# A change to a kernel

A Trainium2 kernel in raw Bass. Each change is traced through the code before it is run; then its result is given, and at the end why.

## The inputs

From the reference program:

~~~python
D_MODEL = 2048
BATCH = 1
SEQ = 512
DEPTH = 1
DEC_BATCH = 1
DEC_SEQ = 64
PAST_LEN = 256
CHUNK = 64
N_META = 16
EPS = 1e-6
MLSTM_H = 8
MLSTM_DH = 128
MLSTM_W = MLSTM_H * MLSTM_DH
HGRN_H = 4
HGRN_DK = 128
HGRN_DV = 128
HGRN_W = HGRN_H * HGRN_DV
RWKV_H = 8
RWKV_DH = 64
RWKV_W = RWKV_H * RWKV_DH
RWKV_RANK_W = 64
RWKV_RANK_A = 64
RWKV_GN_EPS = 64e-5
N_BRANCH = 3
A_SIZES = (MLSTM_W, MLSTM_W, MLSTM_W, MLSTM_H, MLSTM_H, MLSTM_W, MLSTM_W)
B_SIZES = (HGRN_H * HGRN_DK, HGRN_H * HGRN_DK, HGRN_W, HGRN_W)
C_SIZES = (RWKV_W, RWKV_W, RWKV_W, RWKV_RANK_W, RWKV_RANK_A, RWKV_W)
G_SIZES = (D_MODEL,) * N_BRANCH
A_COLS = sum(A_SIZES)
B_COLS = sum(B_SIZES)
C_COLS = sum(C_SIZES)
G_COLS = sum(G_SIZES)
N_IN = A_COLS + B_COLS + C_COLS + G_COLS
kernel_name = 'hybrid_mlstm_hgrn2_rwkv7_stream_step'
~~~

The reference program's inputs, by name, type and shape:

~~~text
x_prompt: float32 [1, 512, 2048]
x_sample: float32 [1, 64, 2048]
state_mlstm_C: float32 [1, 1, 8, 128, 128]
state_mlstm_n: float32 [1, 1, 8, 128]
state_mlstm_m: float32 [1, 1, 8]
state_hgrn_S: float32 [1, 1, 4, 128, 128]
state_rwkv_S: float32 [1, 1, 8, 64, 64]
cache_rwkv_shift: float32 [1, 1, 1, 2176]
meta_tokens: float32 [16, 2048]
norm_pre: float32 [1, 2048]
norm_post: float32 [1, 2048]
w_in: float32 [1, 2048, 15504]
mlstm_b_i: float32 [1, 8]
mlstm_b_f: float32 [1, 8]
mlstm_norm: float32 [1, 1024]
hgrn_lb_logits: float32 [1, 512]
hgrn_norm: float32 [1, 512]
rwkv_mu: float32 [1, 2176]
rwkv_w0: float32 [1, 512]
rwkv_w_up: float32 [1, 64, 512]
rwkv_a0: float32 [1, 512]
rwkv_a_up: float32 [1, 64, 512]
rwkv_k_k: float32 [1, 512]
rwkv_k_a: float32 [1, 512]
rwkv_r_k: float32 [1, 512]
rwkv_gn_g: float32 [1, 512]
rwkv_gn_b: float32 [1, 512]
w_proj_a: float32 [1, 1024, 2048]
w_proj_b: float32 [1, 512, 2048]
w_proj_c: float32 [1, 512, 2048]
w_out: float32 [1, 2048, 2048]
~~~

## The kernel

This version passes the check below. Parts that the changes do not touch are left out, as marked.

~~~python
from contextlib import ExitStack
import numpy as np
import concourse.bass as bass
from concourse import mybir
F32 = mybir.dt.float32
F32R = mybir.dt.float32r
ALU = mybir.AluOpType
ACT = mybir.ActivationFunctionType
AX = mybir.AxisListType
P = 128
D = 2048
KT = D // P
NS, NM, NP = 64, 16, 512
T = NS + NM + NP
# ... lines 15 to 150 left out
    def __add__(self, c):
        n = self.n
        return n.i * (n.per // 2 * self.k) + ((n.base + n.j) // 2 * self.k + c)
class Steps:
    def __init__(self, sem, names):
        self.sem, self.names, self.next = sem, names.split(), 0
        assert len(set(self.names)) == len(self.names)
    def after(self, i, step):
        return self.sem, i * len(self.names) + (self.names.index(step) + 1)
    def done(self, instruction, step):
        assert self.names[self.next % len(self.names)] == step, step
        self.next += 1
        return instruction.then_inc(self.sem, 1)
STEPS = {
    "setup_vector": """
        ones rows_clear i f f_size log_f b g m_max m m_ends ends low_mixed_step low_mixed low_1 low_2
        low_tanh scalar_args head_vectors""",
    "setup_scalar": """
        f_exp f_log m_rows low_exp low_last rows ends scalars""",
    "setup_tensor": """
        rows_turned ends_everywhere""",
    "setup_pool": """
        zeros cleared mlstm_cleared""",
    "mlstm_vector": """
        scalars n0 v_rows v_weighted decay_args probs state1 state2 state3 state4 states inside
        num den_size stats den den_inv aggr den_inv2 h_var h_scale h_unit n_out y""",
    "mlstm_scalar": """
        k_rows decays state_out""",
    "mlstm_tensor": """
        k_turned v_turned scores updates inside carried h_turned states_turned""",
    "mlstm_pool": """
        masked h_mean h_rstd""",
# ... lines 183 to 191 stand in the diff
        y_squares y_squares_hi y_log y_rstd state_out""",
    "rwkv_tensor": """
        ranks kk_lengths kk_turned bE_turned kE_turned bu_ uk_ yb_ yk_ turned0 au1 du1 v_turned turned1 au2 du2 turned2 au3
        du3 bonus_sums turned3 au4 du4 turned4 au5 du5 uk_v turned5 au6 du6 solved u_carried0 y_part0 state_part0 u_carried1 state_part1 y_part1
# ... lines 196 to 202 stand in the diff
        scaled4 args5 scaled5 args6 masked3 masked4 scaled6 masked5 masked6 state1 state2 state3 state4
        states z1 z2 gate o_unit y""",
    "hgrn_scalar": """
        soft log_f decay_exp end_exp exp0 exp1 exp2 k_rows exp3 exp4 exp5 v_rows exp6 o_sum0 o_sum1
        o_sum2 o_sum3 o_sum4""",
    "hgrn_pool": """
        o_mean o_rstd""",
    "hgrn_tensor": """
        pairs7 pairs0 k_turned pairs1 pairs2 pairs3 pairs4 v_turned pairs5 pairs6 updates outputs
        o_turned""",
    "row_hi": """
        a11 a12 s2 a22 s1 s3 s4""",
    "row_lo": """
        a11 a12 s2 a22 s1 s3 s4""",
    "row_sums": """
        s1 s2 s3 s4""",
    "row_products": """
        p1 p2 p6 p4 p5 p7 p3""",
    "row_copies": """
        p1""",
    "row_adds": """
        c11 u2 u5 u3 c22 c21 c12""",
    "row_sigmoids": """
        z o""",
    "row_gates": """
        silu both y""",
    "corner_sums": """
        b22 b22_12 t3 t2_part b21 t2 t4""",
    "corner_hi": """
        t3 t2 t4""",
    "corner_early_lo": """
        t3 t2""",
# ... lines 235 to 271 left out
def build(nc, x_all, w_stream, full_in, masks_in, vecs_in, low_in, c0_in, hgrn_s0, rwkv_s0, norm_post,
          y_prompt, y_sample, c_p, n_p, m_p, hs_p, rs_p, sh_p, c_s, n_s, m_s, hs_s, rs_s, sh_s):
    ctx = ExitStack()
    with ctx:
# ... lines 276 to 335 left out
        def halves(bank, n=HALF):
# ... lines 337 to 424 left out
        cz, cvv, bon, rh = (cv(T) for _ in range(4))
# ... lines 426 to 448 left out
        UU = cv(640, 10, 64)
# ... lines 450 to 457 left out
        ysb = UU[:, :, :].rearrange("p a b -> p (a b)")[:, 0:T]
# ... lines 459 to 467 left out
        yc, ysq, yv = cv(T), cv(T), cv(T)
        y_at = (x1_sums + 1280 + 1) // 2 * 2
        y_hi_r, y_lo_r = (tsum[:, a:a + T] for a in (y_at, y_at + T))
        bon_hi_r, bon_lo_r = tsum[:, 0:T], tsum[:, 2 * T:3 * T]
# ... lines 472 to 534 left out
        A_ = {k: steps(k) for k in ("mlstm_vector", "mlstm_scalar", "mlstm_tensor", "mlstm_pool")}
        C_ = {k: steps(k) for k in ("rwkv_vector", "rwkv_scalar", "rwkv_tensor", "rwkv_pool")}
        B_ = {k: steps(k) for k in ("hgrn_vector", "hgrn_scalar", "hgrn_tensor", "hgrn_pool")}
# ... lines 538 to 546 left out
        P_ = {k: steps(k) for k in ("merge_vector", "merge_scalar", "merge_tensor")}
# ... lines 548 to 781 left out
        def _(pe):
# ... lines 783 to 864 left out
            def turn_setup():
                pt, vt, at = S0["setup_tensor"], S0["setup_vector"], S0["setup_scalar"]
# ... lines 867 to 870 left out
            def setup_ends():
                pt, vt = S0["setup_tensor"], S0["setup_vector"]
                pe.wait_ge(*vt.after(0, "ends"))
                pt.done(mm(brb[:, 0:56], ones8[:, :], ME[0:8, :, :].rearrange("p a b -> p (a b)"), start=True, stop=True), "ends_everywhere")
            pt, vt, at, gt = (A_[k] for k in ("mlstm_tensor", "mlstm_vector", "mlstm_scalar", "mlstm_pool"))
            def turn_kv(N, i, last=None):
# ... lines 877 to 879 left out
                pe.wait_ge(*vt.after(i, "scalars"))
# ... lines 881 to 888 left out
            def scores(i, q_tile):
                pe.wait_ge(*at.after(i, "k_rows"))
                pe.wait_ge(*vt.after(i, "v_rows"))
# ... lines 892 to 896 left out
            def values(i):
                pe.wait_ge(*vt.after(i, "decay_args"))
                pe.wait_ge(*vt.after(i, "v_weighted"))
# ... lines 900 to 906 left out
                pe.wait_ge(*vt.after(i, "probs"))
# ... lines 908 to 911 left out
            def carried(i):
                pe.wait_ge(*vt.after(i, "states"))
# ... lines 914 to 917 left out
            def turn_h(i):
                pe.wait_ge(*vt.after(i, "h_unit"))
# ... lines 920 to 942 left out
            def turn_n():
                pe.wait_ge(*vt.after(NH_A - 1, "y"))
# ... lines 945 to 990 left out
                pe.wait_ge(*R_["copies"].after(p, "p1"))
                row_product(p, "p3", "s4", corner(KHI, THI))
            pe.wait_ge(*added(N_PAIRS - 1, "c21"))
            pt, vt, at, gt = (C_[k] for k in ("rwkv_tensor", "rwkv_vector", "rwkv_scalar", "rwkv_pool"))
            for i in range(NP_C):
                def N(j, i=i):
                    return C_N + C_RUN * i + j
                def ranks():
                    pe.wait_ge(ranks_in, 16 * i + 16)
                    if i:
                        pe.wait_ge(*at.after(i - 1, "state_out"))
                    else:
                        pe.wait_ge(states_out, 16 * (2 * NH_A + 2))
                    pe.wait_ge(*R_["adds"].after(N_PAIRS - 1, "c12"))
                    for h in range(2):
                        for m, bank in enumerate(br):
                            r = slice(64 * m, 64 * m + 64)
                            last = mm(bank[:, 512 * h:512 * h + HALF], low_w[r, :], low[r, HALF * h:HALF * h + HALF], start=True, stop=True)
                    pt.done(last, "ranks")
                def head_sums(bank, hi, lo, step=None):
                    for h in range(2):
                        tok = slice(HALF * h, HALF * h + HALF)
                        mm(bank[:, 512 * h:512 * h + HALF], blocks_r[:, :], hi[:, tok], start=True, stop=False)
                        last = mm(bank[:, 512 * h:512 * h + HALF], blocks_r[:, :], lo[:, tok], start=False, stop=True)
                    if step:
                        pt.done(last, step)
                def lengths():
                    pe.wait_ge(*at.after(i, "kk_squares"))
                    for h in range(2):
                        last = mm(bra[:, 512 * h:512 * h + HALF], blocks, ctmp[:, HALF * h:HALF * h + HALF], start=True, stop=True)
                    pt.done(last, "kk_lengths")
# ... lines 1022 to 1028 stand in the diff
                halves64 = [slice(0, 64), slice(64, 128)]
                late = [(h, c) for h in range(2) for c in range(1, NCH)]
                def span(c):
                    return slice(START[c], START[c] + P)
                def turn_to_rows(src, bank, step, ready):
                    pe.wait_ge(*vt.after(i, ready))
                    for c in range(NCH):
                        last = turn(bank[:, P * c:P * c + P], src[:, span(c)], ident)
                    pt.done(last, step)
                def pairs(lhs, rhs, step, free):
                    pe.wait_ge(*vt.after(i, "rh" if step == "yb_" else "kh"))
                    for f in free:
                        pe.wait_ge(*f)
                    for c in range(NCH):
                        for r, bank in zip(halves64, br):
                            last = mm(bank[:, P * c:P * c + P], lhs[r, span(c)], rhs[r, span(c)], start=True, stop=True)
                    pt.done(last, step)
                UNITS = [(2 * j + m, m) for j in range(5) for m in range(2)] + [(2 * j + m, 1 - m) for j in range(5) for m in range(2)]
                QUARTERS = [(2 * j + m, m ^ across) for j in range(5) for across in range(2) for m in range(2)]
                def place(q, m, crossed):
                    half, n = (q % 2, 5 * m + q // 2) if crossed else (m, q)
                    return halves64[half], n
                def a_d(lv, crossed):
                    for q, m in QUARTERS if crossed else UNITS:
                        r, (to, n) = halves64[m], place(q, m, crossed)
                        first = DD1[r, q, :].rearrange("p (b two w) -> p b two w", two=2, w=1 << lv)[:, :, 0, :]
                        last = mm(bra[to, JOIN_AT + 32 * n:JOIN_AT + 32 * n + 32], AT[r, q, r], first, start=True, stop=True)
                    pt.done(last, f"au{lv}")
                def d_a_d(lv, crossed):
                    for q, m in QUARTERS if crossed else UNITS:
                        r, (at_, n) = halves64[m], place(q, m, crossed)
                        d = DDP[at_, q // 2, r] if crossed else EE0[r, q, :]
# ... lines 1061 to 1063 left out
                def level_a_d(lv):
                    if lv == 1:
                        pe.wait_ge(*at.after(i, "t0"))
                    elif lv == LEVELS - 1:
                        pe.wait_ge(*vt.after(i, "w1"))
                        turn_squares(DD1, lv - 1)
                    else:
                        pe.wait_ge(*vt.after(i, "state0" if lv == 4 else f"inv{lv - 1}"))
# ... lines 1072 to 1081 left out
                def level_d_a_d(lv):
                    pe.wait_ge(*vt.after(i, f"low{lv}"))
# ... lines 1084 to 1099 left out
                def turn_first():
                    pe.wait_ge(*vt.after(i, "inv0"))
                    turn_squares(EE0, 0)
                def w1():
                    pe.wait_ge(*vt.after(i, "inv5"))
# ... lines 1105 to 1109 left out
                def solved():
                    pe.wait_ge(*vt.after(i, "inv6"))
# ... lines 1112 to 1118 left out
                def from_state(c):
                    pe.wait_ge(*vt.after(i, "tv" if c == 0 else f"state{c}"))
                    if c == 0:
                        pe.wait_ge(*at.after(i, "tk"))
                    n = LEN[c]
                    pt.done(mm(bra[0:n, 0:P], TKT[:, c, 0:n], DIAG[c % 2], start=True, stop=True), f"u_carried{c}")
                def to_state(c):
                    ut = utok.rearrange("p a b -> p (a b)")
                    heads = [slice(0, 64), slice(64, 128)]
                    def end_state():
                        L = LEN[c]
                        for key, o in ((c, 768), (5, 256)) if c == 0 else ((c, 768),):
                            for r in heads:
                                mm(bra[r, o:o + 64], bET[0:L, key, r], ut[0:L, r], start=True, stop=False)
                            for r in heads:
                                last = mm(bra[r, o:o + 64], kET[0:L, key, r], vT[0:L, c, r], start=False, stop=True)
                        pt.done(last, f"state_part{c}")
                    def output():
                        L, n = LEN[c], (NS if c == 0 else P)
                        for h, r in enumerate(heads):
                            mm(brb[r, 640 * h:640 * h + L], vT[0:L, c, r], KM[0:L, 5 * h + c, 0:L], start=True, stop=False)
                        for h, r in enumerate(heads):
                            mm(brb[r, 640 * h:640 * h + L], ut[0:L, r], BM[0:L, 5 * h + c, 0:L], start=False, stop=False)
                        for h, r in enumerate(heads):
                            last = mm(brb[r, 640 * h:640 * h + n], DIAG[c % 2][:, r], rh[:, START[c]:START[c] + n], start=False, stop=True)
                        pt.done(last, f"y_part{c}")
                    pe.wait_ge(*vt.after(i, f"u{c}"))
                    if c == 0:
                        output()
                        end_state()
                    else:
                        end_state()
# ... lines 1151 to 1160 stand in the diff
                    pt.done(turn(bra[:, 0:P], RST_END[:, :, :].rearrange("p a b -> p (a b)"), ident), "states_turned")
                product(N(0), {0: [lambda: pe.wait_ge(corner_hi, 1), lambda: pe.wait_ge(corner_lo, 1)], 15: [ranks]}, order=[*range(KH, KT), *range(KH)])
                product(N(1), {9: [lengths]})
                def turned_again(ready, src, bank, step, when):
                    pe.wait_ge(*at.after(i, ready))
                    turn_to_rows(src, bank, step, when)
                plan = [
                    (2, lambda: turn_to_rows(kkh, bra, "kk_turned", "kkh")),
                    (4, lambda: turn_to_rows(bE, brb, "bE_turned", "bE")),
                    (5, lambda: turned_again("kk_rows", kE, bra, "kE_turned", "kE")),
                ]
                free = (at.after(i, "bE_rows"), at.after(i, "kE_rows"))
                for block, name, lhs, rhs in ((7, "bu", bh, kkh), (10, "uk", kh, kkh), (13, "yb", bh, rh), (16, "yk", kh, rh)):
                    plan.append((block, lambda name=name, lhs=lhs, rhs=rhs, free=free: pairs(lhs, rhs, f"{name}_", free)))
                    free = (vt.after(i, name + "1"),)
                plan.append((19, turn_first))
                for lv, first, second in ((1, 22, 24), (2, 26, 27), (3, 29, 30), (4, 34, 35), (5, 37, 38), (6, 41, 44)):
                    plan.append((first, lambda lv=lv: level_a_d(lv)))
                    plan.append((second, lambda lv=lv: level_d_a_d(lv)))
                    if lv == 1:
                        plan.append((second, lambda: turn_to_rows(cvv, brb, "v_turned", "v")))
                plan += [(31, bonus), (39, w1), (46, solved)]
                block = 48
                for c in range(NCH):
                    plan += [(block, lambda c=c: from_state(c)), (block + 1, lambda c=c: to_state(c))]
                    block += 2
                plan += [(block + 2, means), (block + 5, turn_states), (block + 6, variances)]
                products([N(2), N(3), N(4), N(5)], plan, cols=[FULL_COLS, FULL_COLS, EVEN_COLS, EVEN_COLS])
            pt, vt, at = (B_[k] for k in ("hgrn_tensor", "hgrn_vector", "hgrn_scalar"))
            for i in range(NH_B):
                def N(j, i=i):
                    return B_N + B_RUN * i + j
# ... lines 1193 to 1203 left out
                def level_pairs(lv):
                    pe.wait_ge(*vt.after(i, f"scaled{lv}"))
# ... lines 1206 to 1213 left out
                def same_token():
                    pe.wait_ge(*vt.after(i, "k"))
# ... lines 1216 to 1218 left out
                def two_levels(lv):
                    if lv < 0:
                        same_token()
                    else:
                        pe.wait_ge(*vt.after(i, "masked0" if lv == 1 else f"scaled{lv + 1}"))
# ... lines 1224 to 1232 left out
                def outputs():
                    pe.wait_ge(*vt.after(i, "states"))
# ... lines 1235 to 1240 left out
                def turn_o():
                    pe.wait_ge(*vt.after(i, "o_unit"))
# ... lines 1243 to 1246 left out
                def turn_k():
                    pe.wait_ge(*vt.after(i, "khat"))
# ... lines 1249 to 1261 left out
            pt, vt, at = P_["merge_tensor"], P_["merge_vector"], P_["merge_scalar"]
            banks3 = [acc[0], acc[1], bra]
            RANGES = [range(0, 8), range(8, 12), range(12, 16)]
            def merge_pair(i):
                first = isinstance(i, int)
                for j in range(2):
# ... lines 1268 to 1270 left out
                    for b in range(3):
                        if j:
                            pe.wait_ge(*vt.after(i, f"part{b}_0"))
                        elif b == 2 and first:
                            pe.wait_ge(*B_["hgrn_vector"].after(NH_B - 1, "y"))
                        elif b == 2:
                            pe.wait_ge(*vt.after(i, "part0_0"))
# ... lines 1278 to 1294 left out
                pe.wait_ge(*vt.after(i, "part1_1"))
# ... lines 1296 to 1328 left out
        def _(act):
# ... lines 1330 to 1398 left out
            G, V, S, Q = (A_[k] for k in ("mlstm_tensor", "mlstm_vector", "mlstm_scalar", "mlstm_pool"))
# ... lines 1400 to 1526 left out
            G, V, S, Q = (C_[k] for k in ("rwkv_tensor", "rwkv_vector", "rwkv_scalar", "rwkv_pool"))
# ... lines 1528 to 1530 left out
            with looped(act, 0, NP_C) as i:
                def N(j):
                    return Num(C_N, C_RUN, i, j)
# ... lines 1534 to 1571 left out
                S.done(f(bon_hi_r, bon, ACT.Copy), "bonus_hi")
# ... lines 1573 to 1600 left out
                act.wait_ge(*Q.after(i, "square_zeros"))
# ... lines 1602 to 1604 left out
                for c in range(NCH):
                    act.wait_ge(*G.after(i, f"y_part{c}"))
                    for h in range(2):
                        r = slice(64 * h, 64 * h + 64)
                        last = f(ysb[r, START[c]:START[c] + LEN[c]], brb[r, 640 * h:640 * h + LEN[c]], ACT.Copy)
# ... lines 1610 to 1614 left out
                    elif c == NCH - 1:
                        act.wait_ge(*S.after(i, "out4"))
                        S.done(f(y_hi_r, ysb, ACT.Copy), "y_rows_hi")
                act.wait_ge(*V.after(i, "y_centred"))
                S.done(f(ysq, yc, ACT.Square), "y_squares")
                S.done(f(y_hi_r, yc, ACT.Square), "y_squares_hi")
# ... lines 1621 to 1629 left out
            G, V, S = (B_[k] for k in ("hgrn_tensor", "hgrn_vector", "hgrn_scalar"))
# ... lines 1631 to 1639 left out
                def N(j):
                    return B_N + B_RUN * i + j
# ... lines 1642 to 1704 left out
            G, V, S = P_["merge_tensor"], P_["merge_vector"], P_["merge_scalar"]
# ... lines 1706 to 1758 left out
        def _(dve):
            v = nc.vector
            def split_lo(m):
                s = SLOT_OF(m)
                dve.wait_ge(hi_done, m + 1)
                v.tensor_tensor(wlo[:, s, :], wraw[:, s, :], whi[:, s, :].bitcast(F32), ALU.subtract).then_inc(lo_done, 1)
# ... lines 1765 to 1797 left out
            split_lo(2)
# ... lines 1799 to 1827 left out
            split_lo(A_AT + 1)
# ... lines 1829 to 1848 left out
            G, V, S, Q = (A_[k] for k in ("mlstm_tensor", "mlstm_vector", "mlstm_scalar", "mlstm_pool"))
            dve.wait_ge(*S0["setup_pool"].after(0, "mlstm_cleared"))
            split_lo(A_AT + 2)
            def head(N, i, stores=None):
                def own(step):
                    dve.wait_ge(*V.after(i, step))
# ... lines 1855 to 1857 left out
                split_lo(N(3))
# ... lines 1859 to 1872 left out
                split_lo(N(4))
                dve.wait_ge(*G.after(i, "scores"))
                dve.wait_ge(*Q.after(i, "masked"))
# ... lines 1876 to 1891 left out
                split_lo(N(5))
# ... lines 1893 to 1919 left out
                dve.wait_ge(*Q.after(i, "h_rstd"))
# ... lines 1921 to 1947 left out
                def own(step):
                    dve.wait_ge(*S.after(c, step))
# ... lines 1950 to 2020 left out
            split_lo(G_AT + 3)
            corners(0)
            corners(1)
            split_lo(G_AT + 4)
            corners(2)
            split_lo(G_AT + 5)
# ... lines 2027 to 2042 left out
            for p in range(N_PAIRS):
# ... lines 2044 to 2064 left out
                if not top:
                    row_lo(p + 1, "a11")
                dve.wait_ge(*R_["adds"].after(p, "u2"))
                sum_row(p, "p5", u5_row, u2_row, "u5")
                if p and out_gates(p) is None and out_gates(p - 1) is not None:
                    gated(out_gates(p - 1))
                if top:
                    split_lo(C_N)
                else:
                    two_sums(p + 1)
                    third_sum(p + 1)
                sum_row(p, "p7", u3_row, u2_row, "u3")
                if not top:
                    row_lo(p + 1, "a12")
                dve.wait_ge(*R_["adds"].after(p, "u3"))
                dve.wait_ge(gates_out[1], 16 * (PLAIN // 2 + pairs_before(p, True)))
                if p >= 2:
                    dve.wait_ge(y_gated, 16 * pairs_before(p, False))
                sum_row(p, "p5", gbuf[1][:, TH:KEPT], u3_row, "c22")
                sum_row(p, "p4", gbuf[1][:, 0:TH], u3_row, "c21")
                if out_gates(p) is not None:
                    silu(out_gates(p))
                if top:
                    dve.wait_ge(corner_back[1], 16)
                    v.tensor_copy(xl[:, KLO, THI], saved[1]).then_inc(corner_lo, 1)
                sum_row(p, "p3", gbuf[0][:, TH:KEPT], u5_row, "c12")
            G, V, S, Q = (C_[k] for k in ("rwkv_tensor", "rwkv_vector", "rwkv_scalar", "rwkv_pool"))
            with looped(dve, 0, NP_C) as i:
                def N(j):
                    return Num(C_N, C_RUN, i, j)
                def own(step):
                    dve.wait_ge(*V.after(i, step))
# ... lines 2097 to 2103 stand in the diff
                v.tensor_scalar(pv[:, 16:18], pv[:, W0:A0 + 1], -1.0, None, ALU.mult)
                v.tensor_scalar(pv[:, KA1:KA1 + 1], pv[:, K_A:K_A + 1], -1.0, 1.0, ALU.mult, ALU.add)
                v.tensor_copy(PB[0][:, 0:1], pv[:, CACHE + 1:CACHE + 2])
# ... lines 2107 to 2112 stand in the diff
                own("ranks1")
                V.done(v.reciprocal(LL, LL), "decay")
                own("decay")
                V.done(v.tensor_scalar(cb, LL, -float(np.exp(-0.5)), None, ALU.mult), "log_decay")
                own("log_decay")
                V.done(v.tensor_tensor_scan(LL, mask("carry"), cb, 0.0, ALU.mult, ALU.add), "log_sums")
                own("log_sums")
                tt(kkh, LL, cb, ALU.subtract)
                tt(kE[:, 0:NS], LL[:, NS - 1:NS].to_broadcast([P, NS]), LL[:, 0:NS], ALU.subtract)
                tt(kE[:, NS:C0], LL[:, C0 - 1:C0].to_broadcast([P, NM]), LL[:, NS:C0], ALU.subtract)
                tt(kE[:, C0:T].rearrange("p (c n) -> p c n", c=4), LL[:, C0 + P - 1:T:P].unsqueeze(2).to_broadcast([P, 4, P]),
                   LL[:, C0:T].rearrange("p (c n) -> p c n", c=4), ALU.subtract, "log_decay_sums")
                own("streams_apart")
                dve.wait_ge(evac_done, N(0) + 1)
                dve.wait_ge(states_out, i * 64 + 16 * (2 * NH_A + 2))
                mixed(ck, PB[0], DD, pv[:, MU + 1:MU + 2], V, i, "k")
                own("k")
                V.done(v.tensor_scalar(kk, ck, pv[:, K_K:K_K + 1], None, ALU.mult), "kk_raw")
                V.done(v.reciprocal(ca, ca), "a")
                dve.wait_ge(*G.after(i, "kk_lengths"))
                V.done(v.tensor_scalar(split2(ctmp), halves(bra), 1e-24, None, ALU.max), "kk_floor")
                split_lo(N(2))
                own("a")
                V.done(v.tensor_scalar(cb, ca, pv[:, K_A:K_A + 1], pv[:, KA1:KA1 + 1], ALU.mult, ALU.add), "k_factor")
                own("k_factor")
                tt(ck, ck, cb, ALU.mult, "k_new")
                dve.wait_ge(*S.after(i, "kk_rsqrt"))
                v.tensor_copy(PB[0][:, 0:1], pv[:, CACHE + 2:CACHE + 3])
                tt(kk, kk, ctmp, ALU.mult, "kk")
                own("kk")
                dve.wait_ge(*S.after(i, "decay_exps"))
                tt(kkh, kkh, kk, ALU.mult, "kkh")
                tt(cb, kk, ca, ALU.mult, "b")
                own("b")
                tt(bE, kE, cb, ALU.mult, "bE")
                own("bE")
                tt(kE, kE, ck, ALU.mult, "kE")
                tt(bh, kh, cb, ALU.mult, "bh")
                own("bh")
                tt(kh, kh, ck, ALU.mult, "kh")
# ... lines 2153 to 2159 left out
                tt(rh, rh, cr, ALU.mult, "rh")
                V.done(v.scalar_tensor_tensor(out=bon, in0=cr, scalar=pv[:, R_K:R_K + 1], in1=ck, op0=ALU.mult, op1=ALU.mult), "bonus_terms")
                halves64 = [slice(0, 64), slice(64, 128)]
                def masked(dst, h, name, bank, after, step):
                    m = masks[:, CONST_AT[name][0]:CONST_AT[name][0] + 5 * P]
                    dve.wait_ge(*G.after(i, after))
                    tt(dst[:, 5 * h:5 * h + 5, :].rearrange("p a b -> p (a b)"), bank[:, 0:5 * P], m, ALU.mult, step)
                parts_of = bra[:, JOIN_AT:JOIN_AT + 320].rearrange("p (q n) -> p q n", q=10)
                def lower_parts(lv):
# ... lines 2169 to 2171 left out
                    if lv < LEVELS - 1:
                        last = tt(UU[:, :, 0:32], parts_of, masks[:, at:at + 32].unsqueeze(1).to_broadcast([P, 10, 32]), ALU.mult)
# ... lines 2174 to 2176 left out
                def subtract_parts(lv):
                    if lv < LEVELS - 1:
                        for m in range(2):
                            cols = DD1[:, m:10:2, :].rearrange("p q (b two w) -> p q b two w", two=2, w=1 << lv)[:, :, :, 0, :]
                            last = tt(cols, cols, parts_of[:, 5 * m:5 * m + 5, :].rearrange("p q (b w) -> p q b w", w=1 << lv), ALU.subtract)
                        if lv == LEVELS - 2:
                            V.done(last, "inv5_part")
                            own("inv5_part")
                            last = v.tensor_copy(DD1[64:128, 10, :], DD1[64:128, 0, :])
                    else:
                        for h in range(2):
                            last = v.tensor_scalar(DDT[0:64, 5 * h + 1:5 * h + 5, 64:128], bra[0:64, 256 * h:256 * h + 256].rearrange("p (q n) -> p q n", q=4),
                                                   -1.0, None, ALU.mult)
                    V.done(last, f"inv{lv}")
                own("bonus_terms")
                masked(AT, 0, "before", bra, "bu_", "bu0")
                masked(AT, 1, "before", brb, "bu_", "bu1")
                split_lo(N(3))
                masked(KTm, 0, "before", bra, "uk_", "uk0")
                masked(KTm, 1, "before", brb, "uk_", "uk1")
                masked(BM, 0, "causal", bra, "yb_", "yb0")
                masked(BM, 1, "causal", brb, "yb_", "yb1")
                up = CONST_AT["up"][0]
                own("bu1")
                for m, r in enumerate(halves64):
                    last = tt(UU[r, :, 0:32], AT[r, :, 64 * m + 1:64 * m + 64:2],
                              masks[r, up + 32 * m:up + 32 * m + 32].unsqueeze(1).to_broadcast([64, 10, 32]), ALU.mult)
                V.done(last, "low0")
                masked(KM, 0, "causal", bra, "yk_", "yk0")
                masked(KM, 1, "causal", brb, "yk_", "yk1")
                dve.wait_ge(*Q.after(i, "unit_blocks"))
                own("low0")
# ... lines 2209 to 2216 stand in the diff
                HALF_Z = T // 2
                for lv in range(1, LEVELS):
                    dve.wait_ge(*G.after(i, f"au{lv}"))
                    lower_parts(lv)
                    if lv == LEVELS - 1:
                        V.done(v.reciprocal(ybuf[:, HALF_Z:T], ybuf[:, HALF_Z:T]), "z2")
                    dve.wait_ge(*G.after(i, f"du{lv}"))
                    subtract_parts(lv)
                    if lv == 3:
                        dve.wait_ge(*G.after(i, "bonus_sums"))
                        V.done(v.tensor_tensor(split2(bon), halves(brb), split2(cvv), ALU.mult), "bonus")
                        dve.wait_ge(zero_states, 2)
                        v.tensor_copy(DIAG[0][0:64, 0:64], brb[0:64, 896:960])
                        V.done(v.tensor_copy(DIAG[0][64:128, 64:128], brb[64:128, 896:960]), "state0")
                    elif lv == 4:
                        dve.wait_ge(evac_done, N(3) + 1)
                        mixed(cz, PB[1], DD, pv[:, MU + 3:MU + 4], V, i, "z")
                    elif lv == 5:
                        dve.wait_ge(*G.after(i, "uk_v"))
                        own("z")
                        V.done(v.tensor_copy(W1[:, :, :].rearrange("p q n -> p (q n)"), bra[:, 0:640]), "w1")
                        dve.wait_ge(*S.after(i, "z_exp"))
                        V.done(v.tensor_scalar(ybuf[:, :], ybuf[:, :], 1.0, None, ALU.add), "z1")
                        own("z1")
                        V.done(v.reciprocal(ybuf[:, 0:HALF_Z], ybuf[:, 0:HALF_Z]), "z2_part")
                    elif lv == LEVELS - 1:
                        own("z2")
                        tt(cz, cz, ybuf[:, :], ALU.mult, "gate")
                        split_lo(N(5))
                dve.wait_ge(*G.after(i, "solved"))
                V.done(v.tensor_copy(TV[:, :, :].rearrange("p q n -> p (q n)"), bra[:, 0:640]), "tv")
                own("tv")
                ut = utok.rearrange("p a b -> p (a b)")
                for c in range(NCH):
                    n = NS if c == 0 else P
                    dve.wait_ge(*G.after(i, f"u_carried{c}"))
                    if c:
                        dve.wait_ge(*G.after(i, f"y_part{c - 1}"))
                    if c == 0:
                        v.tensor_scalar(ut[NS:C0, 0:P].rearrange("p (h n) -> p h n", h=2), TV[NS:C0, 0:6:5, :], -1.0, None, ALU.mult)
                    V.done(v.scalar_tensor_tensor(out=ut[0:n, 0:P].rearrange("p (h n) -> p h n", h=2), in0=bra[0:n, 0:P].rearrange("p (h n) -> p h n", h=2), scalar=-1.0,
                                                  in1=TV[0:n, c:c + 6:5, :], op0=ALU.mult, op1=ALU.subtract), f"u{c}")
                    dve.wait_ge(*G.after(i, f"state_part{c}"))
                    if c == 0:
                        for r in halves64:
                            last = v.tensor_copy(DIAG[1][r, r], bra[r, 256:320])
                        V.done(last, "state1")
                        for r in halves64:
                            last = v.scalar_tensor_tensor(out=RST_END[r, 1, :], in0=DIAG[0][r, r], scalar=eends[r, 0:1], in1=bra[r, 768:832],
                                                          op0=ALU.mult, op1=ALU.add)
                        V.done(last, "sample_state")
                    else:
                        own(f"state{c}")
                        if c == 1:
                            own("sample_state")
                        for r in halves64:
                            to = DIAG[(c + 1) % 2][r, r] if c < NCH - 1 else RST_END[r, 0, :]
# ... lines 2274 to 2286 stand in the diff
                V.done(v.tensor_scalar(yc, yc, pv[:, GN_G:GN_G + 1], pv[:, GN_B:GN_B + 1], ALU.mult, ALU.add), "y_affine")
                own("y_affine")
                tt(yc, yc, bon, ALU.add, "y_bonus")
                own("y_bonus")
                dve.wait_ge(y_out, i * 16 + 16 * NH_A)
                tt(ybuf[:, 0:NS], yc[:, 0:NS], cz[:, 0:NS], ALU.mult)
                tt(ybuf[:, NS:KEPT], yc[:, C0:T], cz[:, C0:T], ALU.mult, "y")
            sv = shifts[:, 0:32].rearrange("p (i j m) -> p j m i", j=4, m=2)
            pm = shpad[:, :].rearrange("p (m n) -> p m n", m=2)
            dve.wait_ge(*C_["rwkv_scalar"].after(NP_C - 1, "z_exp"))
            for j, at in ((0, 0), (1, 4), (2, 8), (3, 13)):
                v.tensor_copy(pm[:, :, at:at + 4], sv[:, j, :, :])
            E_["shift_vector"].done(v.tensor_copy(pm[:, :, 12:13], shifts[:, 32:34].unsqueeze(2)), "columns")
            G, V, S, Q = (B_[k] for k in ("hgrn_tensor", "hgrn_vector", "hgrn_scalar", "hgrn_pool"))
            def branch_lo(k):
                dve.wait_ge(y_hi, k + 1)
                v.tensor_tensor(xl[:, k, 0:KEPT], YIN[:, place[k], :], xh[:, k, 0:KEPT].bitcast(F32), ALU.subtract).then_inc(y_split, 1)
            def head(i, last_head=False):
                def N(j):
                    return B_N + B_RUN * i + j
                def own(step):
                    dve.wait_ge(*V.after(i, step))
                def regions(lv):
                    if lv < 4:
                        return [(0, T)]
                    return [(0, NS), (C0, T)] if lv < 6 else [(C0, T)]
                def level_args(lv):
                    w = 1 << lv
                    if lv:
                        own(f"scaled{lv - 1}")
                    for a, b in regions(lv):
                        A = AL[:, a:b].rearrange("p (n two w) -> p n two w", two=2, w=w)
# ... lines 2319 to 2324 left out
                split_lo(N(1))
# ... lines 2326 to 2351 left out
                split_lo(N(2))
# ... lines 2353 to 2395 left out
                split_lo(N(3))
# ... lines 2397 to 2418 left out
                split_lo(N(4))
# ... lines 2420 to 2426 left out
                split_lo(N(5))
# ... lines 2428 to 2446 left out
                dve.wait_ge(*Q.after(i, "o_rstd"))
# ... lines 2448 to 2463 left out
            G, V, S = P_["merge_tensor"], P_["merge_vector"], P_["merge_scalar"]
# ... lines 2465 to 2489 left out
            with looped(dve, 0, top) as i:
                for j in range(2):
                    split_lo(Num(PROJ_N, 2, i, j + 1))
                    merged(i, j, Num(PROJ_N, 2, i, j))
            split_lo(OUT_N - 1)
            merged(top, 0, OUT_N - 2)
            split_lo(OUT_N)
# ... lines 2497 to 2521 left out
            with looped(dve, 0, KT // 2) as i:
                for j in range(2):
                    split_lo(Num(OUT_N, 2, i, j + 2))
# ... lines 2525 to 2531 left out
            for m in range(6):
                split_lo(AGAIN_N + m + 2)
# ... lines 2534 to 2541 left out
            with looped(dve, 3, top) as i:
                for j in range(2):
                    split_lo(Num(AGAIN_N, 2, i, j + 2))
# ... lines 2545 to 2556 left out
        def _(pool):
# ... lines 2558 to 2576 left out
            pool.wait_ge(vecs_here, 16)
            g.tensor_copy(LOWP[:, 0:1], vec("low_cache"))
            S.done(g.memset(TK[:, 0, :], 0.0), "cleared")
            pool.wait_ge(*S0["setup_scalar"].after(0, "scalars"))
            pool.wait_ge(*S0["setup_vector"].after(0, "head_vectors"))
            g.memset(num[:, 0, :], 1.0)
            g.memset(aq[:, NS:C0], 0.0)
            g.memset(aggr[:, :, :], 1.0)
            g.memset(smA[:, :, :], 1.0)
            S.done(g.memset(vtok[:, :, P:P + 1], 1.0), "mlstm_cleared")
            G, V, Sc, Q = (A_[k] for k in ("mlstm_tensor", "mlstm_vector", "mlstm_scalar", "mlstm_pool"))
            pool.wait_ge(consts_here, 16)
            pool.wait_ge(masks_here, 16)
            with looped(pool, 0, NH_A) as i:
                m = mask("causal")
                pool.wait_ge(*Sc.after(i, "decays"))
                g.tensor_tensor(WW[0:C0, 0, 0:C0], WW[0:C0, 0, 0:C0], m[0:C0, 0:C0], ALU.mult)
                Q.done(g.tensor_tensor(WW[:, 1:5, :], WW[:, 1:5, :], m[:, P:2 * P].unsqueeze(1).to_broadcast([P, 4, P]), ALU.mult), "masked")
                pool.wait_ge(*V.after(i, "h_var"))
                Q.done(g.tensor_tensor(smA[:, 4, :], smA[:, 3, :], eps[:, :].to_broadcast([P, NCH]), ALU.add), "h_mean")
                pool.wait_ge(*Q.after(i, "h_mean"))
                Q.done(g.tensor_tensor(smA[:, 5, :], smA[:, 4, :], minus_half[:, :].to_broadcast([P, NCH]), ALU.pow), "h_rstd")
            G, V, Sc, Q = (C_[k] for k in ("rwkv_tensor", "rwkv_vector", "rwkv_scalar", "rwkv_pool"))
            pool.wait_ge(*R_["adds"].after(N_PAIRS - 1, "c12"))
            pool.wait_ge(*R_["gates"].after(NH_A - 1, "y"))
            for keys in (bET, kET):
                g.memset(keys[:, 0:6:5, :], 0.0).then_inc(zero_keys, 1)
            for state in DIAG:
                g.memset(state, 0.0).then_inc(zero_states, 1)
            with looped(pool, 0, NP_C) as i:
                pool.wait_ge(*G.after(i, "yk_"))
                unit = CONST_AT["levels"][0] + 64 * (LEVELS - 1)
# ... lines 2609 to 2614 stand in the diff
            g.memset(khtok[NS:C0, 0, :], 0.0).then_inc(zero_rows, 1)
            g.memset(khtok[0:NS, 5, :], 0.0).then_inc(zero_rows, 1)
            for i in range(NH_B):
                pool.wait_ge(*Sc.after(i, "o_sum4"))
                Q.done(g.tensor_scalar(small[:, 48:53], bss[:, 0, :], 1.0 / P, EPS, ALU.mult, ALU.add), "o_mean")
                pool.wait_ge(*Q.after(i, "o_mean"))
                Q.done(g.tensor_tensor(bss[:, 1, :], small[:, 48:53], minus_half[:, :].to_broadcast([P, NCH]), ALU.pow), "o_rstd")
            def row_scales(p, cols):
                a, b = cols
                g.tensor_scalar(small[:, 32 + a:32 + b], small[:, 24 + a:24 + b], 1.0 / D, EPS, ALU.mult, ALU.add).then_inc(out_means[p], 1)
                pool.wait_ge(out_means[p], 1)
                g.tensor_tensor(small[:, 40 + a:40 + b], small[:, 32 + a:32 + b], minus_half[:, :].to_broadcast([P, b - a]), ALU.pow).then_inc(out_rstd[p], 1)
            pool.wait_ge(out_sums[0], 2)
            row_scales(0, (0, 3))
            pool.wait_ge(out_sums[1], 1)
            row_scales(1, (3, 5))
_OUTS = [
    ("y_prompt", (1, NP, D)), ("y_sample", (1, NS, D)),
    ("c_p", (1, 1, 8, P, P)), ("n_p", (1, 1, 8, P)), ("m_p", (1, 1, 8)), ("hs_p", (1, 1, 4, P, P)),
    ("rs_p", (1, 1, 8, 64, 64)), ("sh_p", (1, 1, 1, 2176)),
    ("c_s", (1, 1, 8, P, P)), ("n_s", (1, 1, 8, P)), ("m_s", (1, 1, 8)), ("hs_s", (1, 1, 4, P, P)),
    ("rs_s", (1, 1, 8, 64, 64)), ("sh_s", (1, 1, 1, 2176)),
]
def _columns():
    aq, ak, av, ao, az = 0, 1024, 2048, 3088, 4112
    b, c, g = 5136, 7184, 9360
    at, gate = [None, c + 1536], 0
    for i in range(NH_A):
        at += [x + P * i for x in (ak, av, aq, ao, az)]
        at += [g + P * (gate + k) for k in range(A_GATES)]
        gate += A_GATES
    for i in range(NP_C):
# ... lines 2647 to 2705 left out
~~~

## The check

Each version is built for the chip and then run in the instruction-level simulator with its race detector on. The run must end, and the outputs must be finite and agree with the reference within bounds. A version can fail by a data race, a semaphore race, a deadlock, NaN or inf, wrong values, a read of memory that it has not written, or a refusal by the build. The simulator fills memory that was never written with NaN and refuses most reads of bytes that still belong to an earlier tile.

## Change 1, to the kernel above

~~~diff
--- before.py
+++ after.py
@@ -183,9 +183,9 @@
     "rwkv_vector": """
         vectors negated streams_apart ranks1 decay log_decay log_sums log_decay_sums k_step k kk_raw a kk_floor
         k_factor k_new kk kkh b bE kE bh kh r_step r end_decays rh bonus_terms bu0 bu1 uk0 uk1 yb0 yb1 low0
-        yk0 yk1 inv0_part inv0 bonus_lo v_step v low1 inv1 low2 inv2 low3 inv3 bonus state0 low4 inv4 z_step z low5 inv5_part inv5
+        yk0 yk1 inv0_part inv0 v_step v low1 inv1 low2 inv2 low3 inv3 bonus state0 low4 inv4 z_step z low5 inv5_part inv5
         w1 z1 z2_part low6 z2 inv6 gate tv u0 state1 sample_state u1 state2 u2 state3 u3 state4 u4 state5
-        y_rows_lo y_centred y_squares_lo y_unit y_affine y_bonus y""",
+        y_centred y_unit y_affine y_bonus y""",
     "rwkv_scalar": """
         rank_exps decay_exps kk_squares kk_log kk_rsqrt kk_rows bE_rows kE_rows bonus_hi t0 v_rows
         t1 t2 t3 t4 z_exp t5 tk out0 out1 out2 out3 out4 y_rows_hi
@@ -196,7 +196,7 @@
         u_carried2 state_part2 y_part2 u_carried3 state_part3 y_part3 u_carried4 state_part4 y_part4
         y_sums states_turned y_square_sums""",
     "rwkv_pool": """
-        unit_blocks square_zeros""",
+        unit_blocks square_zeros bonus_lo y_rows_lo y_squares_lo""",
     "hgrn_vector": """
         logit logit0 soft_inv softmax bound rest f1 f2 f3 f k log_copy log_sums end_args args0 scaled0 args1
         ends khat meta_from_zero scaled1 args2 scaled2 args3 masked7 masked0 scaled3 args4 masked1 masked2
@@ -1022,7 +1022,7 @@
                 def bonus():
                     pe.wait_ge(rwkv_in, 32 * i + 32)
                     pe.wait_ge(blocks_here, 1)
-                    pe.wait_ge(*vt.after(i, "bonus_lo"))
+                    pe.wait_ge(*gt.after(i, "bonus_lo"))
                     head_sums(brb, bon_hi_r, bon_lo_r)
                     last = turn(brb[:, 896:1024], r_in, ident)
                     pt.done(last, "bonus_sums")
@@ -1151,10 +1151,10 @@
                         pe.wait_ge(*at.after(i, f"out{c - 1}"))
                         output()
                 def means():
-                    pe.wait_ge(*vt.after(i, "y_rows_lo"))
+                    pe.wait_ge(*gt.after(i, "y_rows_lo"))
                     head_sums(bra, y_hi_r, y_lo_r, "y_sums")
                 def variances():
-                    pe.wait_ge(*vt.after(i, "y_squares_lo"))
+                    pe.wait_ge(*gt.after(i, "y_squares_lo"))
                     head_sums(brb, y_hi_r, y_lo_r, "y_square_sums")
                 def turn_states():
                     pe.wait_ge(*vt.after(i, "y_centred"))
@@ -2097,7 +2097,6 @@
                 def tt(out, a, b, op, step=None):
                     ins = v.tensor_tensor(out, a, b, op)
                     return V.done(ins, step) if step else ins
-                split_lo(N(1))
                 group = dve.snap(i * PAIR_VECS + VEC["pair"])
                 V.done(v.tensor_copy(pv[:, 0:PAIR_VECS], vecs[:, bass.ds(group, PAIR_VECS)]), "vectors")
                 own("vectors")
@@ -2107,6 +2106,7 @@
                 V.done(v.tensor_copy(PB[1][:, 0:1], pv[:, CACHE:CACHE + 1]), "negated")
                 v.memset(PB[0][:, NS + 1:NS + 2], 0.0)
                 V.done(v.memset(PB[1][:, NS + 1:NS + 2], 0.0), "streams_apart")
+                split_lo(N(1))
                 dve.wait_ge(*S.after(i, "rank_exps"))
                 v.tensor_scalar(LL, LL, 1.0, None, ALU.add)
                 V.done(v.tensor_scalar(ca, ca, 1.0, None, ALU.add), "ranks1")
@@ -2209,8 +2209,6 @@
                 tt(EE0[:, 0:10, 1::2], EE0[:, 0:10, 1::2], UU[:, :, 0:32], ALU.subtract, "inv0_part")
                 own("inv0_part")
                 V.done(v.tensor_copy(EE0[64:128, 10, :], EE0[64:128, 0, :]), "inv0")
-                dve.wait_ge(*S.after(i, "bonus_hi"))
-                tt(bon_lo_r, bon, bon_hi_r.bitcast(F32), ALU.subtract, "bonus_lo")
                 dve.wait_ge(evac_done, N(2) + 1)
                 mixed(cvv, PB[0], DD, pv[:, MU + 2:MU + 3], V, i, "v")
                 split_lo(N(4))
@@ -2274,13 +2272,10 @@
                             last = v.scalar_tensor_tensor(out=to, in0=DIAG[c % 2][r, r], scalar=eends[r, c + 1:c + 2], in1=bra[r, 768:832],
                                                           op0=ALU.mult, op1=ALU.add)
                         V.done(last, f"state{c + 1}")
-                dve.wait_ge(*S.after(i, "y_rows_hi"))
-                tt(y_lo_r, ysb, y_hi_r.bitcast(F32), ALU.subtract, "y_rows_lo")
                 split_lo(N(6))
                 dve.wait_ge(*G.after(i, "y_sums"))
                 V.done(v.scalar_tensor_tensor(out=split2(yc), in0=halves(bra), scalar=-1.0 / 64, in1=split2(ysb), op0=ALU.mult, op1=ALU.add), "y_centred")
-                dve.wait_ge(*S.after(i, "y_squares_hi"))
-                tt(y_lo_r, ysq, y_hi_r.bitcast(F32), ALU.subtract, "y_squares_lo")
+                own("state5")
                 dve.wait_ge(*S.after(i, "y_rstd"))
                 tt(yc, yc, yv, ALU.mult, "y_unit")
                 own("y_unit")
@@ -2609,6 +2604,12 @@
                 each = masks[:, unit:unit + 64].unsqueeze(1).to_broadcast([P, 10, 64])
                 Q.done(g.tensor_tensor(EE0[:, 0:10, :], each, each, ALU.mult), "unit_blocks")
                 Q.done(g.memset(DDT[:, :, :], 0.0), "square_zeros")
+                pool.wait_ge(*Sc.after(i, "bonus_hi"))
+                Q.done(g.tensor_tensor(bon_lo_r, bon, bon_hi_r.bitcast(F32), ALU.subtract), "bonus_lo")
+                pool.wait_ge(*Sc.after(i, "y_rows_hi"))
+                Q.done(g.tensor_tensor(y_lo_r, ysb, y_hi_r.bitcast(F32), ALU.subtract), "y_rows_lo")
+                pool.wait_ge(*Sc.after(i, "y_squares_hi"))
+                Q.done(g.tensor_tensor(y_lo_r, ysq, y_hi_r.bitcast(F32), ALU.subtract), "y_squares_lo")
             G, V, Sc, Q = (B_[k] for k in ("hgrn_tensor", "hgrn_vector", "hgrn_scalar", "hgrn_pool"))
             pool.wait_ge(*C_["rwkv_vector"].after(NP_C - 1, "y"))
             pool.wait_ge(*C_["rwkv_scalar"].after(NP_C - 1, "state_out"))
~~~

### Trace

1. The hunks, in order.
- STEPS `rwkv_vector`: drops `bonus_lo`, `y_rows_lo` and `y_squares_lo`.
- STEPS `rwkv_pool`: grows from 2 to 5 names by the same three.
- Tensor `bonus`, `means`, `variances`: waits move from `vt` to `gt`.
- Vector: `split_lo(N(1))` moves from before the `vectors` copy to after `streams_apart`.
- Vector: `bonus_lo` and its wait on `bonus_hi` go.
- Vector: `y_rows_lo` and `y_squares_lo` go with their waits on `y_rows_hi` and `y_squares_hi`; `own("state5")` comes in.
- Pool: the three subtractions are added after `square_zeros`, each behind a scalar wait. Buffers: `bon`, `ysb` (in `UU`), `ysq`, and `tsum` through `bon_hi_r`, `bon_lo_r`, `y_hi_r`, `y_lo_r`.

2. Do the step lists match the emission order? `Steps.done` asserts the next name. Pool emits `unit_blocks`, `square_zeros`, `bonus_lo`, `y_rows_lo`, `y_squares_lo`, exactly the list. Vector goes from `inv0` to `v_step`/`v`, and from `state5` to `y_centred`, `y_unit`, `y_affine`, which matches the edited text. All thresholds come from `i * len(self.names)`, so in iteration 0 `bonus_lo` is 3 and `y_squares_lo` is 5; in iteration 1 they are 8 and 10; in the last they are 5*(NP_C-1)+3 and +5. Old users such as `Q.after(i, "square_zeros")` rescale to 5i+2. The counts agree.

3. Is `gt` the right set on the tensor side? `pt, vt, at, gt = (C_[k] ...` binds it to `rwkv_pool` before the loop, and `products(...)` runs inside that loop, before the later rebinding for hgrn, which does not touch `gt`. The name resolves to the semaphore that Pool increments.

4. Are the operands legal for Pool? `bon`, `ysb` and `ysq` come from `cv`, and the others are `tsum` slices. `ysb` is filled from PSUM by the scalar copy `f(ysb[r, ...], brb[...])`, so Pool never takes the PSUM side. The Trainium skill's GPSIMD reference bars PSUM and lists elementwise work as merely slower. Output dtype is that of the former Vector instruction, the float32r views. The skill does not forbid a Pool subtraction with such an output; residual doubt is small.

5. `bonus_lo` inputs: who writes `bon` and `bon_hi_r`? Vector writes `bon` at `bonus_terms`, scalar writes `f(bon_hi_r, bon, ACT.Copy)` and signals `bonus_hi`. Pool waits for `bonus_hi`. The scalar wait ahead of that copy is in left-out lines, but the copy itself reads `bon` and is not changed, so it must already follow `bonus_terms`. Pool therefore follows both writes.

6. Who can overwrite `bon` under Pool's read? Vector's next write is `bonus`, `v.tensor_tensor(split2(bon), ...)`, behind `G.after(i, "bonus_sums")`. Tensor's `bonus` waits `gt.after(i, "bonus_lo")` before `head_sums`. So the overwrite follows Pool's completion. Between them Vector writes, among others, `cvv`, `UU` columns and `DD1`; `cvv` and `bon` come from separate `cv(T)` calls. `UU` was written at `low0`, before the old `bonus_lo` read `bon`, so those two cannot overlap in the working version.

7. `bon_lo_r` is `tsum[:, 1184:1776]`. Among the earlier readers are the row products. Pool follows `bonus_hi`, hence `bonus_terms`; Vector passed `kk_lengths` before that, and the tensor engine completes matmuls in program order, so those products are over. In iteration 1 the previous `head_sums` readers precede iteration 0's `y_rows_hi`, which Pool itself waited on. The tensor engine reads the new bytes only after `bonus_lo`. The scalar engine may go on to `t0` and later, whose targets are in left-out lines; those cannot be checked here.

8. `y_rows_lo`: `ysb` gets two copies in each of five steps, and `y_rows_hi` comes after `S.after(i, "out4")`. Pool waits `y_rows_hi`, reads `ysb` and `y_hi_r`, writes `y_lo_r`. Tensor `means` waits Pool's step. Vector, having lost its own wait on `y_rows_hi`, reads `ysb` in `y_centred` behind `y_sums`; that chain runs `y_rows_hi`, `y_rows_lo`, `y_sums`, so the bytes are present. During Pool's read Vector only runs `split_lo(N(6))`, on weight slots.

9. `y_squares_lo`: could Pool overwrite `y_lo_r` while the tensor engine still reads it for `y_sums`? Scalar squares only after `y_centred`, Vector issues that only after `y_sums`, and Pool waits `y_squares_hi`. The same chain keeps `y_hi_r` safe, since Pool's first read ended before `y_sums`. `y_squares` precedes `y_squares_hi` on the same counter and engine, so `ysq` is complete. Tensor `variances` then waits 5i+5.

10. Vector's `y_unit` reads and writes `yc`. The removed wait on `y_squares_hi` had ordered it after `y_centred` and after the scalar reads of `yc`. The remaining `y_rstd` wait depends on `y_square_sums`, which needs `y_squares_lo`, which needs `y_squares_hi`. Both orders survive. `own("state5")` waits for an increment already issued on the same queue, so it cannot stall for ever.

11. Can Pool's blocking inside the loop deadlock? For i=0 Pool does `unit_blocks` and `square_zeros` first; the scalar wait on `square_zeros` and Vector's on `unit_blocks` are thus met before any new wait. `bonus_hi` stands before `t0` in scalar's list, and needs nothing from Pool's later steps. Then Pool parks on `y_rows_hi`, reached through the solve; no engine needs a Pool step beyond `bonus_lo` to get there. The next trip's `unit_blocks` needs `yk_` of i+1, later than everything parked on. After the last trip Pool goes on to its wait for `y`. No cycle closes.

12. The moved `split_lo(N(1))`: is `lo_done` still in order? It stands before `split_lo(N(2))`, and nothing between raises `lo_done`. Scalar's `rank_exps` gets `negated` earlier than before, and the tensor engine's `ranks` belongs to `product(N(0))`, whose split precedes. A circular wait is not created by printed lines.

13. The move also takes the `hi_done` wait away from ahead of the writes to `pv` and `PB`. For i>0 Vector has already waited `y_rstd` and `z_exp` of i-1, late in scalar's list, so scalar's uses of those constants and streams are over; only `out`-type and `state_out` work remains unordered. For i=0 the question is whether earlier tenants of `pv` or `PB[1]` are still in use; the allocation and scalar's evacuation lines are left out. That is the open point.

14. Weighing: every printed write and read of the three moved subtractions is ordered through Pool's counter, and the counters agree. The riskiest new access is Pool's read of `bon` against Vector's write of it at `bonus`, closed by `pe.wait_ge(*gt.after(i, "bonus_lo"))` ahead of `bonus_sums`. A race through hidden aliasing after the moved split is the chief remaining danger. The forecast is that the version passes.

Verdict before the run: it passes the check (chance of passing: 82 in 100).

### Result

The version failed with a data race.

~~~text
PsumBankConflict: PSUM bank conflict (core 0): PE WRITE(branch0) and the earlier DVE READ(branch0) both use PSUM bank 5, partitions 0-31, and nothing orders them: the earlier instruction is DVE instruction #1138 and engine PE is only synchronized with DVE instructions through #1137.
Prior Instruction I-19426 : DVE TensorScalarPtr wait:S[rwkv_vector]>=R[DVE_tmp_19423] out=[dt.float32@scratch_set+16885:[[17040, 64], [1, 64]]] in=[dt.float32@scratch_set+16629:[[17040, 64], [1, 64]], dt.float32@rwkv_end_decays_set+5:[[8, 64], [1, 1]], dt.float32@branch0_set+768:[[1024, 64], [1, 64]]] op0=AluOpType.mult reverse0=False op1=AluOpType.add reverse1=False apply_transpose=False is_tensor_scalar_addr=False is_scalar_tensor_tensor=True is_tensor_tensor_scan=False negate_second_output=False 
Current Instruction I-8520 :  PE Matmult out=[dt.float32@branch0_set+512:[[1024, 128], [1, 296]]] in=[dt.float32r@corner_terms_set+6910:[[13824, 128], [1, 296]], dt.float32r@head_blocks_set:[[128, 128], [1, 128]]] start_tensor_calc=True stop_tensor_calc=False tile_size=(128, 128) tile_position=(0, 0) 
~~~

## Trying a fix

The message sets a PE write to `branch0` from column 512, 296 wide, with the `head_blocks` operand, against DVE instruction #1138, which reads column 768 for 64 and writes the state. The write is the second half of `head_sums(bra, y_hi_r, y_lo_r, "y_sums")`. The read is `bra[r, 768:832]` in the last state update, `state5`. Both lie in bank 5. Formerly `means` waited on Vector's `y_rows_lo`, queued after `state5`. The change made it wait on Pool's `y_rows_lo`, which follows `y_rows_hi` and the output copies, and none of these needs `state5`. `own("state5")` stands after Vector's `y_sums` wait, too late. `means` must itself wait for `state5`, at the overwriting engine. `bonus` follows `inv2` through `level_a_d(3)`, and `variances` follows `y_centred` through `turn_states`, so neither needs one.

~~~diff
--- before.py
+++ after.py
@@ -1152,4 +1152,5 @@
                         output()
                 def means():
+                    pe.wait_ge(*vt.after(i, "state5"))
                     pe.wait_ge(*gt.after(i, "y_rows_lo"))
                     head_sums(bra, y_hi_r, y_lo_r, "y_sums")
~~~

With the wait, both halves of `head_sums` into `bra` follow the last state update and every earlier Vector read of that bank. In its trip `state5` needs `u_carried4`, `y_part3` and `state_part4`, which the tensor engine issues before `means`, so no circle arises. `y_centred` comes after `y_sums`, so its increment is ordered after the new wait. The remaining risk is the moved `split_lo(N(1))`, whose effect on earlier users of `pv` and `PB` rests partly on left-out lines. Chance of passing: 86 in 100.

The patched version passed the check.

The run confirms that this wait removes the reported conflict and that no second fault appears; the patched version was not run on a chip. The patch cures the fault and restores only an order that the old wait gave. Pool may still subtract during `state5`. The wait stands ahead of both halves of `head_sums`, so it also holds back the first half, which writes columns 0 to 295 in the other bank; only the second half meets the read of columns 768 to 831. The passing run does not single out the moved `split_lo(N(1))` for proof.

## Why change 1 failed

The rule that decides the case is that accesses by two engines to one PSUM bank and quadrant need ordering, even where their columns differ. It comes from the message and from the Trainium skill's PSUM page. Before the change, one Vector count both named the data and implied every earlier Vector step, `state5` included.

By that page a run on the chip would go wrong if the two overlapped, with an error and wrong reads; a matmul finishing first would also replace state data. How often they would meet was not run.

The trace in hindsight. Step 8 and the forecast of step 14 went wrong. What step 3 says is true, but it stopped short: it checked only that `gt` resolves to Pool's semaphore. Step 8 said "Tensor `means` waits Pool's step" and followed SBUF operands only. Neither asked what else the removed `vt` wait had ordered, nor which `bra` columns `head_sums` overwrites.

Step 8 also says "During Pool's read Vector only runs `split_lo(N(6))`". That is false: nothing makes Pool or Scalar wait for `state5`, so Vector may still be in its last state update.

Step 10 tested the new `own("state5")` for a stall only, not for what it could protect.

Step 13 says that for i>0 "only `out`-type and `state_out` work remains unordered". That is false for the `out` steps: they stand before `y_rstd` in the scalar list, so Vector's wait on `y_rstd` covers them, and only `state_out` comes after it. The slip did not bear on the fault.

The printed `bank[:, 512 * h:512 * h + HALF]`, set against `bra[r, 768:832]`, and the old STEPS order, `state5` and then `y_rows_lo`, would have shown the lost edge. Step 14 looked instead to hidden aliasing after the moved `split_lo`; the patched version keeps that move and passes, so no fault there is shown.

To carry over. When a wait moves to another engine's counter because its named step moved, list every earlier step that the old count also implied. Check each against all that the waiting instructions read or write, taking PSUM by bank and quadrant, and keep a wait for each conflict that nothing else orders.
